# A change to a kernel

A Trainium2 kernel in raw Bass. Each change is traced through the code before it is run; then its result is given, and at the end why.

## The inputs

From the reference program:

~~~python
D_MODEL = 1024
BATCH = 1
SEQ = 256
DEPTH = 1
R_HEADS = 8
R_HEAD_DIM = 64
R_WIDTH = R_HEADS * R_HEAD_DIM
DECAY_LORA = 64
ICLR_LORA = 64
GATE_LORA = 160
LNX_EPS = 64e-5
R_COLS = 3 * R_WIDTH + DECAY_LORA + ICLR_LORA + GATE_LORA
N_Q_HEADS = 8
N_KV_HEADS = 2
GQA = N_Q_HEADS // N_KV_HEADS
HEAD_DIM = 64
N_WIDTH = N_Q_HEADS * HEAD_DIM
KV_WIDTH = N_KV_HEADS * HEAD_DIM
N_COLS = N_WIDTH + 6 * KV_WIDTH + 3 * N_Q_HEADS
CMP_BLOCK = 32
CMP_STRIDE = 16
CMP_HIDDEN = 256
SEL_BLOCK = 64
SEL_TOPK = 16
WINDOW = 512
Q_BLOCK = 128
ROPE_THETA = 500000.0
ROT_DIM = HEAD_DIM // 4
IN_COLS = R_COLS + N_COLS
MIX_WIDTH = R_WIDTH + N_WIDTH
D_FF = ((8 * D_MODEL + 3 * 256 - 1) // (3 * 256)) * 256
NORM_EPS = 1e-6
MASK = -1e30
FORCE = 1e6
DEPTH_2 = 2
CTX_LEN = 256
GRID_W = 64
N_MOD = 9
D_FF_2 = 2816
EPS = 1e-6
NEG_INF = -1e30
NA_HEADS = 4
NA_WIN_H_MAX = 8
NA_WIN_W = 16
NA_QCB = 16
NA_KCB = 32
NA_WIDTH = NA_HEADS * HEAD_DIM
POOL_WINDOWS = (2, 4, 8, 16)
POOL_GROUPS = 4
def setup_inputs(seed=0):
    out = dict(first_inputs(seed))
    for name, value in second_inputs(seed + 1).items():
        if name != "x":
            out[name + "_2"] = value
    return out
def setup_inputs(seed=0):
    import zlib
    import numpy as np
    out = dict(_drawn_inputs(seed))
    spreads = {}
    factors = {'norm_mix': 3.406,
     'w2': 3.703,
     'a0': 3.51,
     'k_k': 3.157,
     'lnx_w': 6.706,
     'lnx_b': 8.0,
     'pe_k': 8.0,
     'bk1': 8.0,
     'pe_v': 2.952,
     'bv1': 8.0,
     'norm_ffn': 3.924,
     'na_rpb_2': 8.0,
     'q_norm_g_2': 8.0,
     'k_norm_g_2': 8.0}
    for name, (base, spread) in spreads.items():
        noise = np.random.default_rng([zlib.crc32(name.encode()), seed]).standard_normal(out[name].shape)
        drawn = base * np.exp(spread * noise) if base else spread * noise
        out[name] = __import__('jax').numpy.asarray(drawn.astype(out[name].dtype))
    for name, factor in factors.items():
        out[name] = (out[name] * factor).astype(out[name].dtype)
    return out
~~~

## The kernel

This version passes the check below. Parts that the changes do not touch are left out, as marked.

~~~python
from contextlib import ExitStack
import math
import numpy as np
import concourse.bass as bass
from concourse import mybir
F32 = mybir.dt.float32
F32R = mybir.dt.float32r
I32 = mybir.dt.int32
ALU = mybir.AluOpType
ACT = mybir.ActivationFunctionType
AX_X = mybir.AxisListType.X
P = 128
D = 1024
KT = D // P
S = 256
T2 = 2 * S
FF = 2816
FT = FF // P
FH = FT // 2
# ... lines 20 to 22 left out
HD = 64
NEG = -1e30
RING = 3
# ... lines 26 to 131 left out
def one(ap):
    return ap.unsqueeze(1)
def wait(eng, sem, v):
    if not isinstance(v, int) or v > 0:
        eng.wait_ge(sem, v)
def chunk_loop(eng, base, n, body, lead=0, unroll=False):
# ... lines 138 to 160 left out
class Product:
    def __init__(self, base, raw0, name, n, kt, mt, tokens, kind, first=0, tile0=0, ada=0, ada_at=(), inner=(0, 0)):
        self.base, self.name, self.n, self.kt, self.mt = base, name, n, kt, mt
        self.tokens, self.kind, self.first = tokens, kind, first
# ... lines 165 to 170 left out
        self.size = kt * mt * P
# ... lines 172 to 175 left out
    def place(self, k):
        return self.raw0 + k + sum(a <= k for a in self.ada_at) + (self.inner[1] if k >= self.inner[0] else 0)
# ... lines 178 to 180 left out
def plan():
    out = []
    n_ada = [0]
    def add(name, n, kt, mt, tokens, kind, first=0, tile0=0, ada_at=(), ):
        base = out[-1].end if out else 0
# ... lines 186 to 189 left out
        out.append(Product(base, raw0, name, n, kt, mt, tokens, kind, first, tile0, n_ada[0], tuple(ada_at),
                           INNER.get(name, (0, 0)) if first == 0 else (0, 0)))
        n_ada[0] += len(ada_at) + out[-1].inner[1]
    def add_gu(name, tokens, half, ada_at=()):
        head = RING if ada_at and half == 0 else 0
        if head:
            add(name, head, KT, 2, tokens, "gu")
        add(name, FH - head, KT, 2, tokens, "gu", half * FH + head, head, ada_at)
# ... lines 198 to 200 left out
    for half in range(2):
        add_gu("w_gu", S, half)
        add("w_dn", KT, FH, 1, S, "down", half * KT)
    for l in range(LAYERS):
        for half in range(2):
            add_gu(f"w_gu1_{l}", T2, half, range(4) if l == 0 and half == 0 else ())
            add(f"w_dn1_{l}", KT, FH, 1, T2, "down", half * KT)
# ... lines 208 to 210 left out
        for half in range(2):
            add_gu(f"w_gu2_{l}", t, half)
            add(f"w_dn2_{l}", KT, FH, 1, t, "down", half * KT)
# ... lines 214 to 218 left out
    downs = [p for p in out if p.kind == "down" and p.first]
# ... lines 220 to 231 left out
def load_order(products):
    out = []
    for pr in products:
# ... lines 235 to 243 left out
def program(nc, dram, out):
    ctx = ExitStack()
    cursor = [16512]
    def place(name, shape, dt, off=None):
        n = int(np.prod(shape[1:])) * 4
        if off is None:
            off = cursor[0]
            cursor[0] += (n + 31) // 32 * 32
        return nc.alloc_sbuf_tensor_at(name, shape, dt, offset=off)
    def sem(name):
        return ctx.enter_context(nc.semaphore(name))
    h = place("h", [P, KT, T2], F32)
    at_a = cursor[0]
    a_hi = place("a_hi", [P, KT, T2], F32R)
    a_lo = place("a_lo", [P, KT, T2], F32R)
    at_f = cursor[0]
    ff_hi = place("ff_hi", [P, FH, T2], F32R)
    ff_lo = place("ff_lo", [P, FH, T2], F32R)
    raw = [place(f"raw{i}", [P, CH], F32) for i in range(RING)]
    at_w = cursor[0]
    w_hi = [place(f"w_hi{i}", [P, CH], F32R) for i in range(RING)]
    w_lo = [place(f"w_lo{i}", [P, CH], F32R) for i in range(RING)]
    consts = place("consts_sb", [P, CN], F32)
    vecs = place("vecs_sb", [P, VN], F32)
    at_mats = cursor[0]
    mats = place("mats_sb", [P, MN], F32)
    mod = place("mod", [P, LAYERS, N_MOD * KT, 2], F32)
    mod_tiles = mod[:].rearrange("p l j w -> p (l j) w")
    gmod = place("gmod", [P, LAYERS, 3, KT, 2], F32)
    half_gate = place("half_gate", [P, LAYERS, 2, KT, 2], F32)
# ... lines 274 to 278 left out
    at_rs = cursor[0]
    first_rs = place("first_rs", [P, S], F32)
    first_gain = place("first_gain", [P, KT], F32)
    sd = place("sd", [P, 8], F32)
    head_sd = place("head_sd", [P, 16], F32)
    rn = place("rn", [P, 40], F32)
    unshift = place("unshift", [P, 15], F32)
    at_sq = cursor[0]
    ctx_sq = place("ctx_sq", [P, S], F32)
# ... lines 288 to 293 stand in the diff
    p1 = place("p1", [P, 25, S], F32, at_f)
    direct = [place(f"direct{i}", [P, CH], F32, at_f + 28672 + 4 * CH * i) for i in range(2)]
    p2 = place("p2", [P, 14, T2], F32, at_f)
    psum = ctx.enter_context(nc.psum_tensor("ps", [P, 8, 512], F32))
    ps = [psum[:, i, :] for i in range(8)]
    def con(name, lo=0, hi=None):
        o, w = CAT[name]
        return consts[:, o + lo:o + (w if hi is None else hi)]
# ... lines 302 to 310 left out
    lo_ready = sem("lo_ready")
    chunk_mult = sem("chunk_mult")
    chunk_drained = sem("chunk_drained")
    silu_ready = sem("silu_ready")
    ffhi_ready = sem("ffhi_ready")
    ff_ready = sem("ff_ready")
    unshift_ready = sem("unshift_ready")
    unshifted = sem("unshifted")
    part_ready = sem("part_ready")
    cmp_folded = sem("cmp_folded")
    own_step = sem("own_step")
    q_squared = sem("q_squared")
    sq_ready = sem("sq_ready")
# ... lines 324 to 329 stand in the diff
    ctx_loaded = sem("ctx_loaded")
    ctx_squared = sem("ctx_squared")
    ms_ready = sem("ms_ready")
    sd_ready = sem("sd_ready")
    inv_ready = sem("inv_ready")
    rs_ready = sem("rs_ready")
    nrm_ready = sem("nrm_ready")
    ahi_ready = sem("ahi_ready")
# ... lines 338 to 356 left out
    products = plan()
# ... lines 358 to 360 left out
    for pr in products:
        gu_before[pr.base] = n_gu
        whole_before[pr.base] = n_whole
        if pr.kind == "gu":
            n_gu += pr.n
            n_whole += pr.n if pr.tokens == S else 0
    def source(pr, i):
# ... lines 368 to 371 left out
        return dram[pr.name][bass.ds(pr.first + i, 1)].rearrange("a p f -> p (a f)") if not isinstance(i, int) \
# ... lines 373 to 378 left out
    a_norms = [k for k in norms if k != "final2"]
    def split_hi(act, c, at, slot, size):
        turn, b = at
        act.wait_ge(landed[b], 16 * (turn + 1))
        wait(act, chunk_mult, c - RING + 1)
        nc.scalar.activation(w_hi[slot][:, 0:size], raw[b][:, 0:size], ACT.Copy).then_inc(hi_ready, 1)
    def split_lo(dve, c, at, slot, size, cols=None, done=None):
        turn, b = at
        dve.wait_ge(hi_ready, c + 1)
# ... lines 388 to 393 stand in the diff
        for m in range(pr.mt):
            for k in range(pr.kt):
                if before is not None:
                    before(m, k)
                w1, w2 = lhs(slot, m, k)
                a1, a2 = rhs(k)
                nc.tensor.matmul(banks[m], w1, a1, start=start and k == 0, stop=False)
                nc.tensor.matmul(banks[m], w1, a2, start=False, stop=False)
                last = nc.tensor.matmul(banks[m], w2, a1, start=False, stop=stop and k == pr.kt - 1)
        last.then_inc(chunk_mult, 1)
    def by_cols(kt, width):
        def lhs(slot, m, k):
            o = k * width + m * P
            return w_hi[slot][:, o:o + P], w_lo[slot][:, o:o + P]
        return lhs
# ... lines 409 to 413 left out
    def multiply_ada_half(pe, at, b, half):
        turn, slot = at
        pe.wait_ge(landed[slot], 16 * (turn + 1))
        n = KT // 2
        for i in range(n):
            k = n * half + i
# ... lines 420 to 427 left out
        turn, slot = at
# ... lines 429 to 437 left out
        turn, slot = pr.loaded(0)
# ... lines 439 to 449 left out
    def drain_ada(dve, a, n, b, turn=None):
        dve.wait_ge(ada_mult, a + n)
        turned[0] += 1
        turn = rt[:, 0:64 * n] if turn is None else turn
        nc.vector.transpose(turn, b).then_inc(ada_turned, 1)
        dve.wait_ge(ada_turned, turned[0])
        to = 2 * a
        nc.vector.tensor_tensor(mod_tiles[:, bass.ds(to, 2 * n), :],
                                turn.rearrange("p (j f) -> p j f", f=32)[:, :, 0:2],
                                vecs[:, bass.ds(VAT["b_ada"][0] + to, 2 * n)].unsqueeze(2)
                                .to_broadcast([P, 2 * n, 2]), ALU.add).then_inc(ada_drained, n)
    early = [AHEAD]
    early_at = next(pr.raw0 for pr in products if pr.name == "w_out") - EARLY
    def early_ada(pe, n=1):
        for _ in range(n):
# ... lines 465 to 467 left out
            at, half = (x // RING, x % RING), (a - first) % 2
            if a - half in PAIRED:
                multiply_ada_half(pe, at, ps[bk][:, 64 * (a - half - first):64 * (a - half - first) + P], half)
# ... lines 471 to 487 left out
        pr = inners[l]
        multiply_ada_half(pe, pr.loaded(pr.inner[0], 0, pr.inner[1] - a), ps[6 + a // 2 % 2][:, S:S + P], a % 2)
    def inner_drain(dve, l, o):
        pr = inners[l]
        drain_ada(dve, pr.ada0 + 2 * o, 2, ps[6 + o % 2][:, S:S + P])
    inners = {"first" if p.name == "w_out" else int(p.name[-1]): p for p in products
              if p.inner[1] and p.kind == "res"}
    alone = {p.norm: p for p in products if p.inner[1] and p.norm}
    def whole(pr):
        return pr.kind == "gu" and pr.tokens == S
    def whole_key(key):
        return key in feeds and whole(feeds[key])
    def tokens_of(pr, i):
        if pr.kind == "proj2" and pr.name != "w_in_0" and IN2[i] not in (1, 2, 6):
            return S
        return pr.tokens
    def columns_of(pr):
        return S + 2 if pr.name == "w_gu2_1" else pr.tokens
    def pe_lead(pe, pr, hooks):
        key, c = pr.norm, pr.base
        lhs = by_part if pr.kind == "gu" else by_cols(pr.kt, pr.mt * P)
        n = tokens_of(pr, 0)
        a_first, a_second = lead_tiles(key)
        pe.wait_ge(lo_ready, c + 1)
        wait(pe, chunk_drained, c - RING + 1)
        for k in range(KT):
# ... lines 514 to 518 left out
            for m in range(pr.mt):
                o = bank(c % RING, m, n)
                w1, w2 = lhs(c % RING, m, k)
                a1, a2 = a_first[:, k, 0:n], a_second[:, k, 0:n]
                nc.tensor.matmul(o, w1, a1, start=k == 0, stop=False)
                nc.tensor.matmul(o, w1, a2, start=False, stop=False)
                last = nc.tensor.matmul(o, w2, a1, start=False, stop=k == KT - 1)
            last.then_inc(chunk_mult if k == KT - 1 else lead_used, 1)
    def pe_second_chunk(pe, pr, lhs):
        c = pr.base + 1
        n = tokens_of(pr, 1)
        pe.wait_ge(lo_ready, c + 1)
        wait(pe, chunk_drained, c - RING + 1)
        for k in range(KT):
            for m in range(pr.mt):
                o = bank(c % RING, m, n)
                w1, w2 = lhs(c % RING, m, k)
# ... lines 536 to 538 left out
                nc.tensor.matmul(o, w1, a1, start=k == 0, stop=False)
                nc.tensor.matmul(o, w2, a1, start=False, stop=False)
                if m == 0:
                    pe.wait_ge(a_ready, last_unit(pr.norm, k, n // S))
                last = nc.tensor.matmul(o, w1, a2, start=False, stop=k == KT - 1)
        last.then_inc(chunk_mult, 1)
    def pe_third_by_halves(pe, pr, lhs):
        c = pr.base + 2
        pe.wait_ge(lo_ready, c + 1)
        wait(pe, chunk_drained, c - RING + 1)
        for w, cols in halves(pr.norm):
            for k in range(KT):
                pe.wait_ge(a_ready, unit(pr.norm, k, w))
                for m in range(pr.mt):
                    o = ps[2 * (c % RING) + m][:, cols]
                    w1, w2 = lhs(c % RING, m, k)
                    a1, a2 = a_hi[:, k, cols], a_lo[:, k, cols]
                    nc.tensor.matmul(o, w1, a1, start=k == 0, stop=False)
                    nc.tensor.matmul(o, w1, a2, start=False, stop=False)
                    last = nc.tensor.matmul(o, w2, a1, start=False, stop=k == KT - 1)
        last.then_inc(chunk_mult, 1)
    def pe_product(pe, pr):
        t = pr.tokens
        lhs = by_part if pr.kind == "gu" else by_cols(pr.kt, pr.mt * P)
        if pr.kind == "down":
            pe.wait_ge(ff_ready, gu_before[pr.base] - 1)
            rhs = lambda k: (ff_hi[:, k, 0:t], ff_lo[:, k, 0:t])
# ... lines 566 to 570 left out
        first = 0
        if whole(pr):
            first = int(pr.norm is not None)
            if pr.norm == "1.2":
                pe.wait_ge(shift_split, 2)
        elif leads(pr.norm):
            pe_second_chunk(pe, pr, lhs)
            first = 2
        elif pr.norm is not None:
# ... lines 580 to 582 left out
            else:
                pe.wait_ge(lo_ready, pr.base + 2)
            wait(pe, chunk_drained, pr.base)
            serial = units_before(pr.norm)
            nh = len(halves(pr.norm))
            for i, ks in [(i, [k]) for k in range(HEAD_K) for i in (0, 1)] + [(2, range(HEAD_K))] \
                    + [(i, range(HEAD_K, KT)) for i in range(RING)]:
                if i == 2 and ks[0] == 0:
                    pe.wait_ge(lo_ready, pr.base + RING)
                slot = (pr.base + i) % RING
                n = tokens_of(pr, i)
                for m in range(pr.mt):
                    for k in ks:
                        a1, a2 = a_hi[:, k, 0:n], a_lo[:, k, 0:n]
                        w1, w2 = lhs(slot, m, k)
# ... lines 598 to 600 left out
                        nc.tensor.matmul(o, w1, a1, start=k == 0, stop=False)
                        nc.tensor.matmul(o, w2, a1, start=False, stop=False)
                        if i == 0 and m == 0:
                            pe.wait_ge(a_ready, serial + nh * (k + 1))
                        last = nc.tensor.matmul(o, w1, a2, start=False, stop=k == KT - 1)
                if ks[-1] == KT - 1:
                    last.then_inc(chunk_mult, 1)
        if pr.kind == "proj2":
            for i in range(first, pr.n):
                c = pr.base + i
                n = tokens_of(pr, i)
                if i == 2 and by_halves(pr.norm):
                    pe_third_by_halves(pe, pr, lhs)
                    continue
                multiply(pe, pr, c, c % RING, [bank(c % RING, m, n) for m in range(2)], lhs,
                         lambda k: (a_hi[:, k, 0:n], a_lo[:, k, 0:n]),
                         before=lambda m, k: k or pe_second(pe, pr, i, m))
            return
        def last_tile(m, k):
            if k == pr.kt - 1:
                pe.wait_ge(ff_ready, gu_before[pr.base])
        def mixed_tile(m, k):
            if m == 0:
                pe_mixed(pe, attend_key(pr), k)
        def body(c, slot, k, r, before=None):
            if pr.kind == "proj1":
                pe_ahead(pe, first + k)
            if first + k == pr.n - 1 and isinstance(c, int) and leads(pr.squares) and "." in pr.squares:
                multiply_shift(pe, feeds[pr.squares])
            if first + k in pr.ada_at:
# ... lines 631 to 636 stand in the diff
            first = 1
        chunk_loop(pe, pr.base + first, pr.n - first, body, unroll=bool(pr.ada_at) or pr.kind == "proj1")
    def second_steps(pr, split, evac, hook, early=lambda: None):
        for i in range(pr.n):
            nxt = RING if i == 0 else i + 1
            if nxt < pr.n and (i == 0 or nxt > RING):
                split(pr.base + nxt, pr.loaded(nxt), (pr.base + nxt) % RING, pr.size)
            q = i - (pr.n - 2)
# ... lines 645 to 653 left out
    def staged(eng, pr, split, evac, chained, evac_ada=None, hi=False):
        head = 0
        if pr.norm is not None:
# ... lines 657 to 666 left out
        soon = pr.squares is not None and pr.tokens == S and pr.ahead is not None
# ... lines 668 to 674 left out
        def body(c, slot, k, r):
            if head + k in pr.ada_at and evac_ada is not None:
# ... lines 677 to 684 left out
        if pr.n - 1 in pr.ada_at and evac_ada is not None:
            evac_ada(pr.ada(pr.n - 1))
        if pr.ahead is not None:
# ... lines 688 to 692 left out
    def staged_whole(eng, pr, body):
        chunk_loop(eng, pr.base, pr.n - 2, lambda c, slot, k, r: body(
            c, slot, k + RING * r, (c + 2, pr.loaded(k + 2, r), (slot + 2) % RING, pr.size)),
            lead=0 if pr.norm is None else RING, unroll=context_ahead(pr, 0))
        for i in (pr.n - 2, pr.n - 1):
            body(pr.base + i, (pr.base + i) % RING, i, two_behind(pr, i))
    def staged_two_ahead(eng, pr, split, evac, hi=False):
# ... lines 700 to 703 left out
        ahead = [] if pr.ahead is None else [0, 1]
# ... lines 705 to 712 left out
    def two_ahead(pr):
        return pr.kind == "down" and pr.tokens == S
# ... lines 715 to 717 left out
    chained = {pr.base: (n > 0 and products[n - 1].ahead is pr) or pr.name == "w_out" for n, pr in enumerate(products)}
    def attend_key(pr):
        return "first" if pr.name == "w_out" else int(pr.name[-1])
    def act_product(act, pr):
        t = pr.tokens
        def split(c, at, slot, size):
            split_hi(act, c, at, slot, size)
        def evac(c, slot, i):
            if pr.squares is not None:
                for m in range(pr.mt):
                    if m < pr.mt - 1 and isinstance(i, int) and i == pr.n - 1:
                        act.wait_ge(res_drained, ress.index(pr) + 1)
                    else:
                        act.wait_ge(chunk_drained, c + 1)
                    q = pr.mt * i + m
                    b = square_buffer(pr, slot, m)
                    wait(act, sq_added, added_before(pr.squares) + q - RING + 1)
                    last = nc.scalar.activation(one(b[:, 0:t]), h[:, bass.ds(q, 1), 0:t], ACT.Square)
# ... lines 736 to 740 left out
                if pr.tokens == S and isinstance(i, int) and i == pr.n - 2:
                    nc.scalar.activation(warm[:], eps[:, 0:1], ACT.Sqrt)
                return
            if pr.kind in ("proj1", "tail1"):
                at = i if pr.kind == "proj1" else IN_SHIFTED
                if at < IN_SHIFTED or pr.kind == "tail1":
                    act.wait_ge(chunk_mult, c + 1)
# ... lines 748 to 764 left out
            if pr.kind == "proj2" and IN2[i] in (4, 5, 6):
                act.wait_ge(chunk_mult, c + 1)
# ... lines 767 to 784 left out
            else:
                act.wait_ge(chunk_mult, c + 1)
                nc.scalar.activation(silu_g[:, 0:t], ps[2 * slot][:, 0:t], ACT.Silu).then_inc(silu_ready, 1)
            act.wait_ge(chunk_drained, c + 1)
            nc.scalar.activation(ff_hi[:, bass.ds(pr.tile0 + i, 1), 0:t], one(gu[slot][:, 0:t]), ACT.Copy).then_inc(ffhi_ready, 1)
# ... lines 790 to 793 left out
        if pr.squares is not None and pr.tokens > S:
# ... lines 795 to 807 left out
    def add_square(dve, key, q, b, t):
        dve.wait_ge(sq_ready, KT * norm_serial(key) + q + 1)
        wait(dve, sq_added, added_before(key) + q)
        nc.vector.tensor_tensor(silu_g[:, 0:t], silu_g[:, 0:t], b[:, 0:t], ALU.add).then_inc(sq_added, 1)
    def dve_product(dve, pr, step, gate=None):
        t = pr.tokens
        def split(c, at, slot, size):
            split_lo(dve, c, at, slot, size)
        def evac_whole(c, slot, i, behind):
# ... lines 817 to 820 left out
            if pr.name == "w_gu2_1":
                nc.vector.scalar_tensor_tensor(gu[slot][:, 0:S], silu_g[:, S:T2], lift_of(pr, i, slot)[1],
                                               silu_g[:, 0:S], ALU.add, ALU.mult).then_inc(chunk_drained, 1)
            else:
                nc.vector.tensor_tensor(gu[slot][:, 0:S], silu_g[:, S:T2], silu_g[:, 0:S],
                                        ALU.mult).then_inc(chunk_drained, 1)
# ... lines 827 to 829 left out
            nc.vector.tensor_tensor(ff_lo[:, bass.ds(pr.tile0 + i, 1), 0:S], one(gu[slot][:, 0:S]),
                                    ff_hi[:, bass.ds(pr.tile0 + i, 1), 0:S].bitcast(F32),
# ... lines 832 to 834 left out
        def evac(c, slot, i):
            first_lead = leads(pr.norm) and isinstance(i, int) and i == 0
            if pr.kind == "gu":
# ... lines 838 to 841 left out
                if first_lead:
# ... lines 843 to 848 left out
                    last.then_inc(chunk_drained, 1)
                else:
                    nc.vector.tensor_tensor(gu[slot][:, 0:t], ps[2 * slot + 1][:, 0:t], silu_g[:, 0:t],
                                            ALU.mult).then_inc(chunk_drained, 1)
                dve.wait_ge(ffhi_ready, u + 1)
                nc.vector.tensor_tensor(ff_lo[:, bass.ds(pr.tile0 + i, 1), 0:t], one(gu[slot][:, 0:t]),
                                        ff_hi[:, bass.ds(pr.tile0 + i, 1), 0:t].bitcast(F32),
                                        ALU.subtract).then_inc(ff_ready, 1)
                return
            if pr.kind == "proj2" and i == 0:
# ... lines 859 to 866 left out
                last.then_inc(chunk_drained, 1)
                return
            dve.wait_ge(chunk_mult, c + 1)
            for m in range(pr.mt):
# ... lines 871 to 881 left out
                elif pr.kind == "proj2":
                    n = tokens_of(pr, i)
                    j = 2 * IN2[i] + m
                    l = int(pr.name[-1])
                    if m == 0 and IN2[i] in (4, 5, 6):
                        dve.wait_ge(q_squared, 5 * l + (2, 4, 5)[IN2[i] - 4])
                    if 8 <= j < 13:
                        last = nc.vector.tensor_scalar(p2[:, j, 0:n], b[:, 0:n], vcol("k_g" if j == 12 else "q_g", l),
# ... lines 890 to 895 stand in the diff
                else:
                    for w in range(t // S):
                        hk = h[:, bass.ds(j, 1), w * S:(w + 1) * S]
                        last = nc.vector.scalar_tensor_tensor(hk, one(b[:, w * S:(w + 1) * S]),
                                                              gate(j, w), hk, ALU.mult, ALU.add)
                if m < pr.mt - 1 and pr.squares is not None and isinstance(i, int) and i == pr.n - 1:
                    last.then_inc(res_drained, 1)
            last.then_inc(chunk_drained, 1)
# ... lines 904 to 912 left out
            if pr.squares is not None and not (isinstance(i, int) and i == pr.n - 1):
                for m in range(pr.mt):
                    add_square(dve, pr.squares, pr.mt * i + m, square_buffer(pr, slot, m), sq_cols(pr))
            if leads(pr.squares):
                if i and pr.kind == "down":
# ... lines 918 to 929 left out
        if pr.squares is not None:
            nc.vector.memset(silu_g[:, 0:sq_cols(pr)], 0.0).then_inc(sq_cleared, 1)
            dve.wait_ge(sq_cleared, norm_serial(pr.squares) + 1)
            if pr.kind == "down" and leads(pr.squares) and pr.squares != "0.0":
# ... lines 934 to 940 left out
    squared = {pr.squares: pr for pr in products if pr.squares is not None}
    ress = [pr for pr in products if pr.kind == "res"]
    projs = [pr for pr in products if pr.kind == "proj2"]
    def sq_cols(pr):
        return T2 if pr.squares == "0.0" else pr.tokens
    def summed_last(key):
        return 1 if key == "mix" else 0 if leads(key) else squared[key].mt
    def added_before(key):
        return sum(KT - summed_last(k) for k in list(norms)[:norm_serial(key)])
    def spreads_before(key):
        return sum(norms[k][1] // S + (k == "ffn") - (k == "0.0") for k in list(norms)[:norm_serial(key)])
# ... lines 952 to 960 left out
    def units_before(key):
        return sum(KT * len(halves(k)) for k in a_norms[:a_norms.index(key)] if not whole_key(k))
# ... lines 963 to 977 left out
    feeds = {pr.norm: pr for pr in products if pr.norm is not None}
    lead_keys = [k for k in a_norms if k != "mix"]
    after_res = [pr.squares for pr in ress if pr.tokens == T2]
# ... lines 981 to 985 left out
    def leads_before(key):
        return sum(KT * len(lead_halves(k)) for k in lead_keys[:lead_keys.index(key)])
# ... lines 988 to 994 left out
        if pr.squares in ("0.2", "1.2") and i < 2:
# ... lines 996 to 1005 left out
        first, second = lead_tiles(key)
# ... lines 1007 to 1029 left out
    def context_ahead(pr, i):
        return pr.name == "w_gu" and pr.first == FH and i < KT
    def copy_shift(dve, key):
        wait(dve, lift_mult, lifted(key))
        l, n = int(key[0]), int(key[2])
        nc.vector.tensor_copy(shift_c[:, :, 0:2], mod[:, l, 3 * n * KT:(3 * n + 1) * KT, :]).then_inc(shift_ready, 1)
    def dve_scaled(dve, pr, c, to):
        dve.wait_ge(chunk_mult, c + 1)
# ... lines 1038 to 1041 left out
    def lift_of(pr, i, slot):
        if pr.norm is not None and isinstance(i, int) and i == 0:
            return lift[:, 0, 0:1], lift[:, 1, 0:1]
        return lifts[slot][:, 0:1], lifts[slot][:, 1:2]
    def dve_both_scaled(dve, pr, c, slot, i):
        dve.wait_ge(chunk_mult, c + 1)
        if pr.name == "w_gu2_1" and not (pr.norm is not None and isinstance(i, int) and i == 0):
# ... lines 1049 to 1053 left out
    def unit_order(key):
        if by_halves(key):
            return [(k, [part]) for part in halves(key) for k in range(KT)]
# ... lines 1057 to 1065 left out
    def splits_left(key, low=False):
        pr = feeds.get(key)
        if pr is None:
            return []
        done = 0 if not any(p.ahead is pr for p in products) else 1 if low and (key == "0.0" or whole(pr)) else 2
        return [(pr.base + i, pr.loaded(i), (pr.base + i) % RING, pr.size) for i in range(done, 2 if whole(pr) else RING)]
    def act_norm(act, key):
        n = norm_serial(key)
        left = splits_left(key)
        if key == "mix":
            for k in range(KT):
                wait(act, sq_added, k - RING + 1)
# ... lines 1078 to 1085 left out
        for c, at, slot, size in left[1:-1] if key == "mix" else left:
            split_hi(act, c, at, slot, size)
        if key == "1.2":
            act.wait_ge(chunk_mult, feeds[key].base)
# ... lines 1090 to 1092 left out
        for k, parts in unit_order(key):
            if leads(key) and key not in after_res:
                if k < KT - 1:
                    act.wait_ge(lead_used, (KT - 1) * lead_keys.index(key) + k + 1)
                else:
                    act.wait_ge(chunk_mult, feeds[key].base + 1)
# ... lines 1099 to 1158 left out
    def dve_norm(dve, key, step):
# ... lines 1160 to 1198 left out
        for k in range(0 if by_halves(key) or whole_key(key) else KT):
# ... lines 1200 to 1210 left out
            if key == "mix" and k in (1, 2):
                split_lo(dve, *left[k - 1], slice(CH // 2, CH), lo_ready)
# ... lines 1213 to 1215 left out
        if by_halves(key):
            for part in halves(key):
                w, c = part
                dve.wait_ge(rs_ready, spreads_before(key) + w + 1)
                for k in range(KT):
                    nc.vector.scalar_tensor_tensor(nrm_tile(key, k)[:, c], h[:, k, c], gain(key, k, w), rs_bank(w),
                                                   ALU.mult, ALU.mult).then_inc(nrm_ready, 1)
                    if k:
                        lower(k - 1, [part])
                lower(KT - 1, [part])
# ... lines 1226 to 1313 left out
    th = temp("th", [P, 3, S], at_f + 25 * K1)
# ... lines 1315 to 1328 left out
    pp = [temp(f"pp{i}", [P, 2, 256], at_f + (28 + 2 * i) * K1) for i in range(2)]
    qq = [temp(f"qq{i}", [P, 8, CHUNK], at_f + (32 + 2 * i) * K1) for i in range(2)]
    ut = [temp(f"ut{i}", [P, 8, CHUNK], at_f + (36 + 2 * i) * K1) for i in range(2)]
    st = [temp(f"st{i}", [P, 4, CHUNK], at_f + (40 + i) * K1) for i in range(3)]
# ... lines 1333 to 1335 left out
    pt = [temp(f"pt{i}", [P, 2, 512], at_f + (36 + 4 * i) * K1) for i in range(2)]
    prep = temp("prep", [P, 5, T2], at_w)
    vt = temp("vt", [P, 3, 4, P], at_f + 28 * K1)
# ... lines 1339 to 1341 left out
    nb = temp("nb", [P, 4, 2, S], at_f + 28 * K1)
    nbt = temp("nbt", [P, 8, HD], at_f + 36 * K1)
    pu = [temp(f"pu{i}", [P, 2, S + 32], at_f + 38 * K1 + 2304 * i) for i in range(2)]
# ... lines 1345 to 1369 left out
    def dve_tables(dve, step):
# ... lines 1371 to 1376 left out
        for part in (TWO_PI_HI, TWO_PI_MID, TWO_PI_LO):
            step(nc.vector.scalar_tensor_tensor(cos1[:], sin1[:], -part, cos1[:], ALU.mult, ALU.add))
# ... lines 1379 to 1458 left out
    RA = counts(["lat", "krsq", "sigw", "aa", "kksqrt", "glat", "exps", "gcopy"] + [f"tok{e}" for e in (0, 2, 4, 6)]
                + [f"{n}.{i}" for i in range(2) for n in ("pw2", "pw2t")] + [f"w1.{i}" for i in range(2)]
# ... lines 1461 to 1463 left out
    RP = counts(["zw", "za", "kkss", "kspread", "g", "bonus"] + [f"tok{e}" for e in range(8)]
                + [f"gram1.{i}" for i in range(2)] + [f"gram2.{i}" for i in range(2)]
                + [f"{n}.{i}" for i in range(2) for n in ("pw2", "pw2t")] + [f"w1.{i}" for i in range(2)]
# ... lines 1467 to 1501 left out
    def pe_ahead(pe, k):
# ... lines 1503 to 1522 left out
        elif k == 11:
# ... lines 1524 to 1526 left out
            pe.wait_ge(chunk_drained, 10)
            pe_cmp(pe, 0)
    def act_ahead(act, k, c):
        A = nc.scalar.activation
        if k == 1:
            act.wait_ge(chunk_drained, 1)
            A(th[0:HD, 0, :], p1[0:HD, 12, :], ACT.Tanh)
            A(th[:, 1, :], p1[:, 13, :], ACT.Sigmoid).then_inc(rw_act, 1)
        elif k == 3:
            act.wait_ge(chunk_drained, 3)
# ... lines 1537 to 1554 left out
    def dve_ahead(dve, k):
        V = nc.vector
        dve.wait_ge(chunk_drained, k + 1)
# ... lines 1558 to 1579 left out
    def dve_rwkv(dve, step):
        V = nc.vector
        dve.wait_ge(chunk_drained, 13)
# ... lines 1583 to 1640 left out
        def grow(n, before, bk):
            for i in range(2):
                dve.wait_ge(rw_pe, RP[f"{n}.{i}"])
                dve.wait_ge(rw_dve, RD[f"{before}.{i}"])
# ... lines 1645 to 1733 left out
    def act_rwkv(act):
        A = nc.scalar.activation
        act.wait_ge(chunk_drained, 13)
# ... lines 1737 to 1758 left out
        for i in range(2):
            copy("w1", w1t, i, 2)
# ... lines 1761 to 1770 left out
        act.wait_ge(chunk_drained, 13)
        A(sgt[0:24, :], p1[32:56, 24, :], ACT.Sigmoid).then_inc(pr_act, 1)
    def pe_rwkv(pe):
# ... lines 1774 to 1776 left out
        pe.wait_ge(chunk_drained, 11)
# ... lines 1778 to 1811 left out
        half = [slice(0, HD), slice(HD, P)]
        def gram(i, lhs, banks):
            for m in range(4):
                for c in range(2):
                    t = slice(i * P + c * CHUNK, i * P + (c + 1) * CHUNK)
                    for par in range(2):
                        b = ps[banks + par][half[c], m * P:(m + 1) * P].rearrange("p (a b) -> p a b", a=2)
                        last = M(b, lhs[half[par], m, t], ar[half[par], m, :, t], start=True, stop=True)
            return last
        def eight(n, i, bk, lhs, rhs):
            for j in range(8):
                for c in range(2):
                    last = M(ps[4 * i + bk][half[c], j * CHUNK:(j + 1) * CHUNK], lhs(j, half[c]), rhs(j, half[c]),
# ... lines 1825 to 1830 left out
        for i in range(2):
            gram(i, bt, 4 * i)
            for m in range(4):
                for c in range(2):
                    t = slice(i * P + c * CHUNK, i * P + (c + 1) * CHUNK)
                    for par in range(2):
                        last = M(ps[4 * i + 2 + par][half[c], m * P:m * P + CHUNK], ar[half[par], m, 0, t],
                                 bt[half[par], m, t], start=True, stop=True)
# ... lines 1839 to 1846 left out
        for i in range(2):
            pe.wait_ge(rw_dve, RD[f"gram2.{i}"])
            eight("w1", i, 2, of(ak, i), tok_of(v_tok, i))
# ... lines 1850 to 1881 left out
        for i in range(2):
            pe.wait_ge(rw_dve, RD[f"tinv.{i}"])
            for j in range(8):
                par, m = j // 4, j % 4
                for c in range(2):
                    last = M(ps[4 * i + c][half[par], m * CHUNK:(m + 1) * CHUNK], a_tok[half[c], i, tok_cols(j)],
                             tinv[i][half[c], j, :], start=True, stop=True)
            last.then_inc(rw_pe, 1)
            eight("qv", i, 2, of(tinv, i), of(w1t, i))
        def outer(c, i, lhs, rhs, first):
            for m in range(4):
                for par in range(2):
                    j = 4 * par + m
                    last = M(ps[SBK][half[par], m * CHUNK:(m + 1) * CHUNK], lhs[half[c], i, tok_cols(j)],
                             rhs(j, half[c]), start=first and m == 0, stop=not first, skip_group_check=True)
            return last
        def outputs(i):
            for c in range(2):
                for m in range(4):
                    for par in range(2):
                        j = 4 * par + m
                        o = ps[4 + 2 * i + c][half[par], m * CHUNK:(m + 1) * CHUNK]
                        M(o, v_tok[half[c], i, tok_cols(j)], rk[i][half[c], j, :], start=m == 0, stop=False,
                          skip_group_check=True)
                        last = M(o, ut[i][half[c], j, :], rb[i][half[c], j, :], start=False, stop=False,
                                 skip_group_check=True)
            last.then_inc(rw_pe, 1)
            for other in range(2):
                if other:
                    pe.wait_ge(rw_pe, RP[f"yo.{i}"])
                for m in range(4):
                    for par in range(2):
                        c = par ^ other
                        t = slice(i * P + c * CHUNK, i * P + (c + 1) * CHUNK)
                        last = M(ps[4 + 2 * i + c][half[par], m * CHUNK:(m + 1) * CHUNK],
                                 st[(2 * i + c) % 3][half[par], m, :], ar[half[par], m, 1, t],
                                 start=False, stop=True, skip_group_check=True)
            last.then_inc(rw_pe, 1)
        for i in range(2):
            pe.wait_ge(rw_act, RA[f"p.{i}"])
            for c in range(2):
# ... lines 1923 to 1925 left out
                for m in range(4):
                    for par in range(2):
                        last = M(ps[UB + par][half[c], m * CHUNK:(m + 1) * CHUNK],
                                 pp[i][half[par], c, m * CHUNK:(m + 1) * CHUNK], st[s % 3][half[par], m, :],
# ... lines 1930 to 1941 left out
                if s == 0:
                    pe.wait_ge(chunk_drained, 13)
# ... lines 1944 to 1997 left out
                j.col, j.tile, j.tok = i * P, 4 + m, mixed_at("first")
# ... lines 1999 to 2039 left out
        slot = (score_slot(key) + j % 2) % RING
# ... lines 2041 to 2045 left out
    def pe_scores(pe, key, t):
        _, jobs, j0 = stage_of[key]
        j, x = j0 + t, jobs[t]
        wait(pe, at_exp, j - 1)
# ... lines 2050 to 2057 left out
    def pe_attend(pe, key):
        _, jobs, j0 = stage_of[key]
        if key != "first":
            pe_second_end(pe, key)
            pe.wait_ge(chunk_drained, projs[key].end)
        def turn(j, x):
            for par in range(2):
                pe.wait_ge(at_norm, 2 * j + par + 1)
                wait(pe, at_pt, 2 * (j - 1) + par + 1)
# ... lines 2067 to 2070 left out
        def pv(j, x):
            shared = j - j0 < inners[key].inner[1]
            pe.wait_ge(at_pt, 2 * j + 2)
            if j % 2 == 0:
                wait(pe, at_olo, j // 2 - 1)
            o = o_cols(j // 2)[:, x.col:x.col + P]
            for n, (v, off) in enumerate(x.values):
                for par in range(2):
                    last = nc.tensor.matmul(o[HALF[par]], v[par], pt[j % 2][:, par, off:off + P],
                                            start=n == 0 and not shared,
                                            stop=x.cmp is None and n == len(x.values) - 1, skip_group_check=shared)
            if x.cmp is not None:
# ... lines 2083 to 2087 left out
        for t in range(n + 3):
# ... lines 2089 to 2092 left out
            if 3 <= t < inners[key].inner[1] + 3:
# ... lines 2094 to 2098 left out
                if t % 2:
                    wait(pe, at_olo, (j0 + t - 3) // 2 - 1)
# ... lines 2101 to 2105 left out
    def act_attend(act, key):
        _, jobs, j0 = stage_of[key]
        n = len(jobs)
        def exps(t, par):
# ... lines 2110 to 2112 left out
            wait(act, at_trans, 2 * (j - 2) + par + 1)
            for s in range(x.segs):
                c = slice(s * S, s * S + x.width)
                src = (ss[j % 2] if x.scaled else s_banks(key, j))[:, par, c]
                last = nc.scalar.activation(probs(key, t, j)[:, par, c], src, ACT.Exp, bias=nm[:, 2 * t + par, s:s + 1],
                                            scale=1.0 if x.scaled else SCALE if x.rn is None
# ... lines 2119 to 2121 left out
        def turned(t, par):
            j, x = j0 + t, jobs[t]
            act.wait_ge(at_trans, 2 * j + par + 1)
            if par == 0:
                wait(act, at_pv, j - 1)
# ... lines 2127 to 2149 left out
    def dve_max(dve, key, t, step):
# ... lines 2151 to 2155 left out
        if x.scaled:
            wait(dve, at_exp, j - 1)
# ... lines 2158 to 2171 left out
        if x.rn is not None:
# ... lines 2173 to 2177 left out
    def dve_weigh(dve, key, u, step):
# ... lines 2179 to 2183 left out
        if x.gates is not None:
# ... lines 2185 to 2195 left out
    def dve_attend(dve, key, step):
# ... lines 2197 to 2199 left out
        first = EARLY_JOBS
        if key != "first":
            dve_weigh(dve, key, 1, step)
            dve_second_end(dve, key)
            dve.wait_ge(chunk_drained, projs[key].end)
# ... lines 2205 to 2221 left out
    PA = counts(["gate", "vt", "gt", "cexp", "cst0", "cst1", "cst2", "cst3", "rhi"])
# ... lines 2223 to 2239 left out
    def pe_first(pe):
# ... lines 2241 to 2246 left out
        pe.wait_ge(pr_act, PA["gate"])
# ... lines 2248 to 2379 left out
    def pe_second(pe, pr, i, m):
# ... lines 2381 to 2388 left out
        if (i, m) == (3, 0):
            pe.wait_ge(chunk_drained, pr.base + 2)
# ... lines 2391 to 2395 left out
        elif (i, m) == (4, 0):
            pe.wait_ge(chunk_drained, pr.base + 3)
# ... lines 2398 to 2410 left out
        elif (i, m) == (5, 1):
# ... lines 2412 to 2419 left out
            pe.wait_ge(chunk_drained, pr.base + 5)
            turn(4, 7)
        elif (i, m) == (6, 1):
# ... lines 2423 to 2425 left out
            pe.wait_ge(chunk_drained, pr.base + 6)
# ... lines 2427 to 2518 left out
    def load_bias(eng, l):
        for q in range(4):
            for i in range(2):
                for r in range(2):
                    base = (4 * l + q) * 15 * 31 + (7 - (2 * i + r)) * 31 - 48
                    src = bass.AP(dram["rpb"].tensor, base, [[1, HD], [31, 4], [1, HD]])
# ... lines 2525 to 2566 left out
    todo = list(products)
    def take(n):
        return [("product", todo.pop(0)) for _ in range(n)]
    def take_ffn():
        n = 1
        while n < len(todo) and todo[n].norm is None and todo[n].kind in ("gu", "down"):
# ... lines 2573 to 2587 left out
    def _(sp):
# ... lines 2589 to 2591 left out
        def load_ada(sp, b, a, half):
            if half is None:
# ... lines 2594 to 2596 left out
            src = dram["w_ada"][a - half:a - half + 2].rearrange("c p x -> p c x")
            sp.dma_start(raw[b][:].rearrange("p (c x) -> p c x", c=2),
                         src[:, :, n * half:n * (half + 1)]).then_inc(landed[b], 16)
        lifts = {pr.base: lifted(key) + 1 for key, pr in feeds.items() if "." in key}
        freed_by = [[(ada_mult, ada + 1)] if ada >= 0 else [(lo_ready, c + 1)] + [(lift_mult, lifts.get(c))] * (c in lifts)
                    for c, ada in load_order(products)]
        for pr in products:
# ... lines 2604 to 2608 left out
            def load(c, slot, k, r, pr=pr):
# ... lines 2610 to 2627 left out
                if pr.kind == "proj2" and k == RING:
                    sp.wait_ge(chunk_mult, pr.base)
# ... lines 2630 to 2632 left out
            if pr.name == "w_out":
                for a in range(AHEAD, EARLY):
# ... lines 2635 to 2640 left out
                    half = (a - first) % 2
                    load_ada(sp, x % RING, a, half if a - half in PAIRED else None)
# ... lines 2643 to 2652 left out
    def _(pool):
        pool.wait_ge(ctx_loaded, 16)
        square_ctx(pool)
        for l in range(LAYERS):
            pool.wait_ge(chunk_drained, projs[l].base + 4)
# ... lines 2658 to 2661 left out
        for kind, x in flow:
# ... lines 2663 to 2673 left out
    def _(act):
# ... lines 2675 to 2679 left out
        for kind, x in flow:
            if kind == "norm":
                if drained:
                    act.wait_ge(chunk_drained, drained)
# ... lines 2684 to 2696 left out
    def _(dve):
# ... lines 2698 to 2708 left out
        for kind, x in flow:
# ... lines 2710 to 2718 left out
            elif kind == "product":
                gate = None
                if x.name.startswith("w_dn1"):
                    l = int(x.name[-1])
                    gate = lambda j, w, l=l: half_gate[:, l, 0, bass.ds(j, 1), w:w + 1].rearrange("p a b -> p (a b)")
                elif x.name.startswith("w_dn2"):
                    l = int(x.name[-1])
                    gate = lambda j, w, l=l: half_gate[:, l, 1, bass.ds(j, 1), w:w + 1].rearrange("p a b -> p (a b)")
                elif x.name in ("w_out_0", "w_out_1"):
                    l = int(x.name[-1])
                    gate = lambda j, w, l=l: mod[:, l, bass.ds(5 * KT + j, 1), w:w + 1].rearrange("p a b -> p (a b)")
                dve_product(dve, x, step, gate)
# ... lines 2731 to 2740 left out
def kernel(**inputs):
# ... lines 2742 to 2750 left out
    def ffn(gate, up):
        return _np.concatenate([chunks(gate, P), chunks(up, P)], axis=2)
    def down(w):
        return _np.concatenate([chunks(w[:FH * P], P), chunks(w[FH * P:], P)], axis=0)
# ... lines 2755 to 2823 left out
~~~

## The check

Each version is built for the chip and then run in the instruction-level simulator with its race detector on. The run must end, and the outputs must be finite and agree with the reference within bounds. A version can fail by a data race, a semaphore race, a deadlock, NaN or inf, wrong values, a read of memory that it has not written, or a refusal by the build. The simulator fills memory that was never written with NaN and refuses most reads of bytes that still belong to an earlier tile.

## Change 1, to the kernel above

~~~diff
--- before.py
+++ after.py
@@ -288,6 +288,7 @@
     at_silu = cursor[0]
     silu_g = place("silu_g", [P, T2], F32)
     gu = [place(f"gu{i}", [P, T2], F32) for i in range(RING)]
+    ff_both = place("ff_both", [P, 2, FH, T2], F32R, at_f)
     nrm = place("nrm", [P, KT, T2], F32, at_f)
     lead_res_hi = place("lead_res_hi", [P, KT, T2], F32R, at_f + 8192)
     lead_res_lo = place("lead_res_lo", [P, KT, T2], F32R, at_f + 24576)
@@ -324,6 +325,7 @@
     sq_added = sem("sq_added")
     sq_cleared = sem("sq_cleared")
     res_drained = sem("res_drained")
+    high_added = sem("high_added")
     head_lo = sem("head_lo")
     turned_ready = sem("turned_ready")
     first_rms = sem("first_rms")
@@ -388,6 +390,21 @@
         cols = slice(0, size) if cols is None else cols
         nc.vector.tensor_tensor(w_lo[slot][:, cols], raw[b][:, cols], w_hi[slot][:, cols].bitcast(F32),
                                 ALU.subtract).then_inc(lo_ready if done is None else done, 1)
+    def paired(pr):
+        return pr.kind == "down" and pr.tokens == S and not pr.first
+    def pairs_before(pr):
+        return sum(p.n for p in products if paired(p) and p.base < pr.base)
+    def multiply_pairs(pe, pr, c, slot, lhs, before=None):
+        pe.wait_ge(lo_ready, c + 1)
+        wait(pe, chunk_drained, c - RING + 1)
+        b = ps[2 * slot]
+        for k in range(pr.kt):
+            if before is not None:
+                before(0, k)
+            w1, w2 = lhs(slot, 0, k)
+            nc.tensor.matmul(b.rearrange("p (a t) -> p a t", a=2), w1, ff_both[:, :, k, 0:S], start=k == 0, stop=False)
+            last = nc.tensor.matmul(b[:, 0:S], w2, ff_hi[:, k, 0:S], start=False, stop=k == pr.kt - 1)
+        last.then_inc(chunk_mult, 1)
     def multiply(pe, pr, c, slot, banks, lhs, rhs, start=True, stop=True, before=None):
         pe.wait_ge(lo_ready, c + 1)
         wait(pe, chunk_drained, c - RING + 1)
@@ -631,6 +648,9 @@
                 pe.wait_ge(ada_drained, pr.ada(first + k))
                 wait(pe, chunk_drained, c - RING + 1)
                 multiply_ada(pe, pr.loaded(first + k, 0, 1), ps[6][:, 0:64])
+            if paired(pr):
+                multiply_pairs(pe, pr, c, slot, lhs, before)
+                return
             multiply(pe, pr, c, slot, [bank(slot, m, t) for m in range(pr.mt)], lhs, rhs, before=before)
         if pr.kind in ("down", "res"):
             body(pr.base, pr.base % RING, 0, 0, last_tile if pr.kind == "down" else mixed_tile)
@@ -890,6 +910,16 @@
                                                        None, ALU.mult)
                     else:
                         last = nc.vector.tensor_copy(p2[:, j, 0:n], b[:, 0:n])
+                elif paired(pr):
+                    hk = h[:, bass.ds(j, 1), 0:S]
+                    for half in range(2):
+                        part = one(b[:, S * half:S * (half + 1)])
+                        if half:
+                            dve.wait_ge(high_added, pairs_before(pr) + j + 1)
+                        last = nc.vector.tensor_tensor(hk, part, hk, ALU.add) if gate is None else \
+                            nc.vector.scalar_tensor_tensor(hk, part, gate(j, 0), hk, ALU.mult, ALU.add)
+                        if not half:
+                            last.then_inc(high_added, 1)
                 elif gate is None:
                     hk = h[:, bass.ds(j, 1), 0:t]
                     last = nc.vector.tensor_tensor(hk, one(b[:, 0:t]), hk, ALU.add)
~~~

### Trace

1. Hunks in order.
 - Hunk 1: `ff_both` `[P, 2, FH, T2]` F32R at `at_f`, a view without cursor growth.
 - Hunk 2: one more semaphore, `high_added`.
 - Hunk 3: `paired`, `pairs_before` and `multiply_pairs`. The last writes all 512 columns of `ps[2 * slot]`, reads `ff_both` and `ff_hi`, waits on `lo_ready` and `chunk_drained`, and increments `chunk_mult`.
 - Hunk 4: the PE `body` sends paired products there.
 - Hunk 5: the DVE `evac` adds bank columns 0:256 and 256:512 to `h` in two instructions, with `high_added` between them.

2. Address of the view. FH = 22 // 2 = 11 and T2 = 512, so `ff_hi` takes 11 * 512 * 4 = 22528 bytes per partition. That is 704 * 32, so `(n + 31) // 32 * 32` adds no padding. `ff_lo` starts at `at_f + 22528`, and the first stride of `ff_both` is also 11 * 512 elements = 22528 bytes. Plane 0 is therefore `ff_hi` and plane 1 is `ff_lo`. The view ends at `at_f + 45056`, where `raw0` begins. No byte outside the two buffers is named.

3. Who writes those bytes? Nothing writes through the name `ff_both`. ACT writes `ff_hi[:, tile0 + i, 0:t]`, and DVE writes `ff_lo[:, tile0 + i, 0:S]`, both F32R tensors. For k = 0..10 the new read takes columns 0:256 of each plane, exactly the bytes the old `rhs` lambda named with t = 256. The memory is fixed by explicit offset, and the file already lays `nrm`, `p1` and `p2` over the same region. The view is sound in bytes and dtype; whether the builder keys anything on the name cannot be read here.

4. Which products are paired? `kind == "down"`, `tokens == S` and `first == 0` select `w_dn` half 0, and a `w_dn2` half 0 if its `t` is S; the line setting `t` is left out. `columns_of` gives `w_gu2_1` S + 2 columns, which suggests layer 1. Each has n = 8, kt = 11, mt = 1. The half-1 products have `first` = 8 and keep `multiply`.

5. Is the last ff tile ready when read? `pe_product` waits `ff_ready >= gu_before - 1`, which covers k = 0..9. For chunk 0, `body(..., last_tile)` passes `before`, and `multiply_pairs` calls `before(0, k)` ahead of the matmul; at k = 10 that waits `ff_ready >= gu_before`. `ff_ready` rises on the `ff_lo` subtract, which reads `ff_hi` after `ffhi_ready`, so the low plane and the high plane are both complete. Later chunks follow on the same PE queue. Both planes are covered, although the low one is now read in the first matmul of each k.

6. Operand shapes. The output `b.rearrange("p (a t) -> p a t", a=2)` is `[P, 2, 256]`, 512 fp32, one 2 KiB bank. The moving operand `ff_both[:, :, k, 0:S]` is `[P, 2, 256]` with 512 columns. The Trainium skill's TensorE page allows a moving operand of 128×512, and its PSUM page one bank of output. The partition dimension comes from dim 0 and the later dims are steps along the partition. These are legal.

7. Accumulation by hand. At k = 0 `start=True` covers the full bank: columns 0:256 get w1·hi, 256:512 get w1·lo. Then w2·hi, `start=False`, adds into 0:256, whose bits are set. At k = 5 the first matmul adds into all 512 and the second into 0:256. At k = 10 the last carries `stop=True`. The sum of halves is w1·hi + w2·hi + w1·lo, the former three products. No second start occurs within the bank, so no bits are cleared midway.

8. Does the unstopped right half matter? The `stop` matmul names only columns 0:256, while DVE also reads 256:512. The Trainium skill's PSUM page says `last_mm` acts as 0x0 on hardware and that the zero region is the whole bank. The file passes `skip_group_check=True` in places such as `outer`, where some column blocks have no start of their own; here every column got a start. How the check ends a group is not visible; this remains a small risk rather than a traced failure.

9. Bank reuse. Chunk c of slot 0 writes bank 0, slot 1 bank 2, slot 2 bank 4. Before the first write, `wait(pe, chunk_drained, c - RING + 1)` requires chunk c - 3 drained; that chunk is the last user of the slot's banks. The visible ada work uses `ps[6 + ...]`. The bank choice in `early_ada` is left out, but its placement is near `w_out`, not in these products. The newly occupied columns 256:512 meet the same slot wait, which is per bank anyway.

10. DVE side, first trip. `dve.wait_ge(chunk_mult, c + 1)` passes after the last matmul of the chunk, and matmuls complete in order. Half 0: `part` is `[P, 1, 256]`, `hk` is `[P, 1, 256]`; h += left, then `high_added` = 1. Half 1 waits `pairs_before + 0 + 1` = 1, then h += right, incrementing `chunk_drained`. The same-engine read of `h` needs a semaphore, since the Trainium skill's VectorE page says DRAIN does not make it safe; this wait supplies it.

11. Middle and last trips. At j = 3 the increment makes 4 and the wait asks 4; at j = 7, 8 and 8. If a second product is paired, `pairs_before` = 8, so its first wait asks 9 after the ninth increment. No later increment can be issued before the wait passes, as both sit on one queue. A rolled loop turns j into an expression, as `dve.wait_ge(chunk_mult, c + 1)` already takes. The definition of j for this kind is left out; with `first` = 0 and mt = 1 its use in `h` makes it i.

12. Does `chunk_drained` cover both reads? It rises on half 1, which starts only after half 0 completed. PE cannot rewrite the bank early. Each DVE instruction has one PSUM tensor input, `part`; `h` is in SBUF and `gate(j, 0)` is a `[P, 1]` scalar. For `w_dn` the gate is None and a plain add is used.

13. Is `b` wide enough? Its assignment in `evac` is left out. The uses `b[:, 0:n]` and `b[:, w * S:(w + 1) * S]` slice it themselves, which fits a whole bank; no printed line shows it narrowed to 256.

14. WAR on ff. The next `gu` overwrites ff tiles under waits that rest on `chunk_mult`; it is still incremented by the final matmul, after both reads of each k. Counts per chunk for `chunk_mult` and `chunk_drained` stay at one, so no downstream threshold shifts.

15. Weighing. No printed line gives a fault. The riskiest new access is the DVE read of columns 256:512, written only by matmuls with `stop=False`; `last.then_inc(chunk_mult, 1)` with `dve.wait_ge(chunk_mult, c + 1)` orders it, and the full-bank start makes its values right. The h update is closed by `dve.wait_ge(high_added, pairs_before(pr) + j + 1)`. Residual doubt lies in the group check and the unseen width of `b`. The version is expected to pass.

Verdict before the run: it passes the check (chance of passing: 75 in 100).

### Result

The version read memory that it had not written, or went out of bounds.

~~~text
RuntimeError: Attempt to read data for sbuf tensor ff_both_84 (id: 41) accessed memory that's potentially conflicting with
  - ff_hi_52 (line 252, 
~~~

## Trying a fix

The message refuses a read through `ff_both_84` (id 41) of bytes belonging to `ff_hi_52`; its line 252 is the allocation in `place`, and the rest of the list is cut. ACT writes `ff_hi` and DVE writes `ff_lo`; then `multiply_pairs` reads `ff_both[:, :, k, 0:S]`. The addresses agree: `ff_lo` lies 11 * 512 * 4 = 22528 bytes after `ff_hi`. But hunk 1's `place(..., at_f)` made a third tensor that nothing writes, so its reads meet bytes owned by another. Waits cannot cure that. A repair that keeps the 512-column matmul needs the writes and both kinds of read in one tensor. Making `ff_hi` and `ff_lo` slices of one allocated `ff_both` mends every writer at the definitions and keeps the 512-column matmul. No other printed line reads through an unwritten alias of them.

~~~diff
--- before.py
+++ after.py
@@ -258,6 +258,7 @@
     a_lo = place("a_lo", [P, KT, T2], F32R)
     at_f = cursor[0]
-    ff_hi = place("ff_hi", [P, FH, T2], F32R)
-    ff_lo = place("ff_lo", [P, FH, T2], F32R)
+    ff_both = place("ff_both", [P, 2, FH, T2], F32R)
+    ff_hi = ff_both[:, 0, :, :]
+    ff_lo = ff_both[:, 1, :, :]
     raw = [place(f"raw{i}", [P, CH], F32) for i in range(RING)]
     at_w = cursor[0]
@@ -289,5 +290,4 @@
     silu_g = place("silu_g", [P, T2], F32)
     gu = [place(f"gu{i}", [P, T2], F32) for i in range(RING)]
-    ff_both = place("ff_both", [P, 2, FH, T2], F32R, at_f)
     nrm = place("nrm", [P, KT, T2], F32, at_f)
     lead_res_hi = place("lead_res_hi", [P, KT, T2], F32R, at_f + 8192)
~~~

One tensor now owns both planes, so the paired read names the tensor that was written. It takes 45056 bytes, as the two did, so `raw0` and every later offset stay. No wait or count moves. Slicing an access pattern again is already done with `ps` and `mod_tiles`. Risks are a left-out use that needs a tensor handle, and faults hidden so far: the group check on columns 256:512 without a stop, and the width of `b`. A pass is more likely than not. Chance of passing: 77 in 100.

The patched version passed the check.

The run confirms that one allocation for both planes satisfies the check; it was not run on a chip. The patch only quiets the check: addresses, waits and matmuls are as before, and it gives up no part of the change. The cause's "No other printed line reads through an unwritten alias of them" rests partly on left-out lines: `p1[32:56, 24, :]` is read in print, while the writes of `p1` are left out.

## Why change 1 failed

The deciding rule is the check's own sentence, that the simulator "refuses most reads of bytes that still belong to an earlier tile"; the message shows that ownership goes by tensor. Before the change, the `rhs` lambda read `ff_hi` and `ff_lo` through the tensors that ACT and DVE had written.

By the code a chip would read the intended bytes in either version: `ff_ready` and `last_tile` order them, and an operand is a start address with steps, as the Trainium skill's SBUF page states.

The trace in hindsight. Step 3 went wrong. It found the deciding fact, "Nothing writes through the name `ff_both`", then closed with "The view is sound in bytes and dtype; whether the builder keys anything on the name cannot be read here". The check's text had stated ownership before the run.

The comparison with `nrm`, `p1` and `p2` assumed that overlaying alone was the question. Those are separate tensors sharing space: a printed line writes `p2` through its own name, and another writes `nrm_tile(key, k)`, whose definition is left out, and raises `nrm_ready`. `ff_both` was read only. Calling it a "view" in steps 1 and 2 hid that `place` calls `nc.alloc_sbuf_tensor_at` and makes a new tensor.

Step 15 then named PSUM columns 256:512 as the riskiest access and left the alias out; the patched version passed with that access unchanged. Its "No printed line gives a fault" is false, since the hunk that places `ff_both` at `at_f` and the read in `multiply_pairs` are both printed. The address arithmetic of step 2 and the counts of steps 10 and 11 hold.

To carry over. When a change reads existing bytes through a newly placed tensor at the same offset, check that the last write of them before the read goes through that same tensor; for most reads, matching addresses and waits do not satisfy a checker that tracks ownership by tensor.
